# A change to a kernel

A Trainium2 kernel in raw Bass. Each change is traced through the code before it is run; then its result is given, and at the end why.

## The inputs

From the reference program:

~~~python
D_MODEL = 1024
BATCH = 1
SEQ = 512
DEPTH = 1
DEC_BATCH = 8
DEC_SEQ = 4
PAST_LEN = 256
PAGE_SIZE = 128
HEAD_DIM = 64
H_A = 6
H_B = 6
C_GROUPS = 4
C_GROUP_DIM = 64
W_A = H_A * HEAD_DIM
W_B = H_B * HEAD_DIM
W_C = C_GROUPS * C_GROUP_DIM
MIX_WIDTH = W_A + W_B + W_C
IN_WIDTH = 3 * W_A + 3 * W_B + 2 * W_C
MOBA_BLOCK = 256
MOBA_TOPK = 3
MOBA_QBLOCK = 64
SB_QBLOCK = 128
CHUNK = 128
D_FF = 4 * D_MODEL
DEEPNORM_ALPHA = (2 * DEPTH) ** 0.25
DEEPNORM_BETA = (8 * DEPTH) ** -0.25
LN_EPS = 1e-5
kernel_name = 'hymba_moba_stickbreak_gmlp_deepnorm_step'
_drawn_inputs = setup_inputs
def setup_inputs(seed: int = 0) -> dict:
    key = jax.random.key(seed)
    ks = jax.random.split(key, 24)
    n_pages = PAST_LEN // PAGE_SIZE
    n_used = DEC_BATCH * n_pages
    n_pool = n_used + n_used // 4
    f32 = jnp.float32
    nrm = lambda k, shape, s: jax.random.normal(k, shape, f32) * s
    cshape = (DEPTH, n_pool, PAGE_SIZE, H_A, HEAD_DIM)
    cshape_b = (DEPTH, n_pool, PAGE_SIZE, H_B, HEAD_DIM)
    page_table = jax.random.permutation(ks[6], n_pool)[:n_used].astype(jnp.int32).reshape(DEC_BATCH, n_pages)
    w_in = nrm(ks[7], (DEPTH, D_MODEL, IN_WIDTH), D_MODEL ** -0.5)
    col = jnp.arange(IN_WIDTH)
    is_value = ((col >= 2 * W_A) & (col < 3 * W_A)) | ((col >= 3 * W_A + 2 * W_B) & (col < 3 * W_A + 3 * W_B))
    w_in = w_in * jnp.where(is_value, DEEPNORM_BETA, 1.0).astype(f32)
    return {
        'x_prompt': nrm(ks[0], (BATCH, SEQ, D_MODEL), 1.0),
        'x_sample': nrm(ks[1], (DEC_BATCH, DEC_SEQ, D_MODEL), 1.0),
        'cache_k_a': nrm(ks[2], cshape, 1.0),
        'cache_v_a': nrm(ks[3], cshape, 1.0),
        'cache_k_b': nrm(ks[4], cshape_b, 1.0),
        'cache_v_b': nrm(ks[5], cshape_b, 1.0),
        'page_table': page_table,
        'ln_in_g': 1.0 + nrm(ks[8], (D_MODEL,), 0.02),
        'ln_in_b': nrm(ks[9], (D_MODEL,), 0.02),
        'w_in': w_in,
        'w_out': nrm(ks[10], (DEPTH, MIX_WIDTH, D_MODEL), MIX_WIDTH ** -0.5 * DEEPNORM_BETA),
        'w_spatial': nrm(ks[11], (DEPTH, C_GROUPS, CHUNK, CHUNK), CHUNK ** -0.5),
        'b_spatial': 1.0 + nrm(ks[12], (DEPTH, C_GROUPS, CHUNK), 0.1),
        'ln_c_g': 1.0 + nrm(ks[13], (DEPTH, C_GROUPS, C_GROUP_DIM), 0.02),
        'ln_c_b': nrm(ks[14], (DEPTH, C_GROUPS, C_GROUP_DIM), 0.02),
        'ln1_g': 1.0 + nrm(ks[15], (DEPTH, D_MODEL), 0.02),
        'ln1_b': nrm(ks[16], (DEPTH, D_MODEL), 0.02),
        'w_ff1': nrm(ks[17], (DEPTH, D_MODEL, D_FF), D_MODEL ** -0.5 * DEEPNORM_BETA),
        'w_ff2': nrm(ks[18], (DEPTH, D_FF, D_MODEL), D_FF ** -0.5 * DEEPNORM_BETA),
        'ln2_g': 1.0 + nrm(ks[19], (DEPTH, D_MODEL), 0.02),
        'ln2_b': nrm(ks[20], (DEPTH, D_MODEL), 0.02),
    }
def setup_inputs(seed=0):
    import zlib
    import numpy as np
    out = dict(_drawn_inputs(seed))
    spreads = {}
    factors = {'b_spatial': 2.86,
     'ln_c_b': 2.917,
     'ln1_g': 7.824,
     'ln1_b': 7.8,
     'ln2_g': 8.055,
     'ln2_b': 8.361}
    for name, (base, spread) in spreads.items():
        noise = np.random.default_rng([zlib.crc32(name.encode()), seed]).standard_normal(out[name].shape)
        drawn = base * np.exp(spread * noise) if base else spread * noise
        out[name] = __import__('jax').numpy.asarray(drawn.astype(out[name].dtype))
    for name, factor in factors.items():
        out[name] = (out[name] * factor).astype(out[name].dtype)
    return out
~~~

## The kernel

This version passes the check below. Parts that the changes do not touch are left out, as marked.

~~~python
from contextlib import ExitStack
import numpy as np
import concourse.bass as bass
from concourse import mybir
ALU = mybir.AluOpType
ACT = mybir.ActivationFunctionType
AX_X = mybir.AxisListType.X
F32 = mybir.dt.float32
F32R = mybir.dt.float32r
I32 = mybir.dt.int32
P = 128
D_MODEL = 1024
KT = D_MODEL // P
SEQ = 512
NB = 8
NQ = 4
NS = NB * NQ
T = SEQ + NS
HALF = T // 2
QT = SEQ // P
HD = 64
H = 6
PAIRS = H // 2
W_ATT = H * HD
GROUPS = 4
W_C = GROUPS * HD
PAST = 256
PAGE = 128
PAGES = PAST // PAGE
CHUNK = 128
# ... lines 31 to 36 left out
assert max(SEQ, PAST + NQ) <= 2 * MOBA_BLOCK and MOBA_TOPK >= 2
SLOPES = [0.25, 0.0625, 0.015625, 0.00390625, 0.5, 0.125]
NEG = -1e30
SK = PAST + NS
IN_UNITS = 22
OUT_UNITS = D_MODEL // P
FG = 4
NG = D_FF // (P * FG)
FF_UNITS = 2 * NG * FG
UNITS = IN_UNITS + OUT_UNITS + FF_UNITS
STAGE = 2
# ... lines 48 to 53 stand in the diff
    for name, cols in sizes:
        out[name] = (at, cols)
        at += cols
    return out, at
CONST, CONSTS = _pack(("ident", P), ("below_neg", P), ("upto", P), ("mean", P))
S_CONST, S_CONSTS = _pack(("s_bias", 2 * SK), ("s_neg", 2 * SK), ("s_head", W_ATT),
                          ("s_pick", 16), ("s_chunk", NS))
def hybrid_layer(nc, x_prompt, x_sample, weights, cache_k_a, cache_v_a, cache_k_b, cache_v_b,
# ... lines 62 to 67 left out
    x_rows = [x_prompt[0, t * P:(t + 1) * P, :] for t in range(QT)]
# ... lines 69 to 73 left out
    rows = [P] * QT + [NS]
    with ExitStack() as ctx:
        def sb(name, shape, dt=F32, to=None):
            return (to or ctx).enter_context(nc.sbuf_tensor(name, shape, dt))
        def sem(name):
            return ctx.enter_context(nc.semaphore(name))
        cst = sb("cst", [P, CONSTS])
        h_hi = sb("h_hi", [P, KT, T], F32R)
        h_lo = sb("h_lo", [P, KT, T], F32R)
        m_hi = sb("m_hi", [P, KT, T], F32R)
        m_lo = sb("m_lo", [P, KT, T], F32R)
        w_raw = sb("w_raw", [P, STAGE, KT * P])
        w_hi = sb("w_hi", [P, RING, KT * P], F32R)
# ... lines 87 to 92 stand in the diff
        id_r = sb("id_r", [P, P], F32R)
        below_r = sb("below_r", [P, P], F32R)
        early = ExitStack()
        s_cst = sb("s_cst", [P, S_CONSTS], to=early)
        sb_r = sb("sb_r", [P, 4, SK], F32R, to=early)
        k_t0 = sb("k_t0", [P, 2, PAGES, PAIRS, PAGE], to=early)
        ptab = sb("ptab", [1, NB * PAGES], I32, to=early)
        early.close()
        res = sb("res", [P, KT, T])
        ph = ExitStack()
        xin = sb("xin", [P, QT + 1, D_MODEL], to=ph)
        x_n = sb("x_n", [P, KT, T], to=ph)
# ... lines 105 to 108 left out
        x_rs = sb("x_rs", [P, QT + 1], to=ph)
        x_sh = sb("x_sh", [P, QT + 1], to=ph)
# ... lines 111 to 114 left out
        kv_new = [sb(f"kv_new{y}", [NS, 2, W_ATT], to=after_x) for y in range(2)]
# ... lines 116 to 139 left out
        v_pg = sb("v_pg", [P, 4, PAGES, W_ATT], to=sa)
        sw = [sb(f"sw{j}", [P, SK], to=sa) for j in range(2)]
        s_prob = sb("s_prob", [P, SK], to=sa)
        s_pt = sb("s_pt", [P, 3, P], to=sa)
        s_om = sb("s_om", [P, W_ATT], to=sa)
        s_st = sb("s_st", [P, 8], to=sa)
# ... lines 146 to 153 left out
        r_sum = sb("r_sum", [P, T], to=ff)
        sq_sum = sb("sq_sum", [P, T], to=ff)
# ... lines 156 to 158 left out
        wo_hi = sb("wo_hi", [P, OUT_UNITS - RING, KT * P], F32R, to=wo)
        wo_lo = sb("wo_lo", [P, OUT_UNITS - RING, KT * P], F32R, to=wo)
# ... lines 161 to 169 left out
        acc = ctx.enter_context(nc.psum_tensor("acc", [P, 4, 512], F32))
        s_bank = [ctx.enter_context(nc.psum_tensor(f"s_bank{j}", [P, 512], F32)) for j in range(2)]
        t_bank = ctx.enter_context(nc.psum_tensor("t_bank", [P, 512], F32))
        o_bank = ctx.enter_context(nc.psum_tensor("o_bank", [P, 512], F32))
        def c_(name, r=P, lo=0, hi=None):
            where, t = (CONST, cst) if name in CONST else (S_CONST, s_cst)
            at, n = where[name]
            return t[0:r, at + lo:at + (n if hi is None else hi)]
        def ident(r):
            return c_("ident", r, 0, r)
        x_loaded = [sem(f"x_loaded{t}") for t in range(QT + 1)]
        const_loaded = sem("const_loaded")
        x_rec, xn_even, xn_odd, hi_even, hi_odd, h_even, h_odd = (
            sem(n) for n in ("x_rec", "xn_even", "xn_odd", "hi_even", "hi_odd", "h_even", "h_odd"))
# ... lines 184 to 187 left out
        hi_done, lo_done = sem("hi_done"), sem("lo_done")
        half_done = sem("half_done")
        acc_act, acc_dve = sem("acc_act"), sem("acc_dve")
        x_stat, x_std, x_norm = sem("x_stat"), sem("x_std"), sem("x_norm")
# ... lines 192 to 202 left out
        o_ready, mhi_ready, m_ready = sem("o_ready"), sem("mhi_ready"), sem("m_ready")
        gelu_done, vt_ready, vt_read, v_chain, v_sq = sem("gelu_done"), sem("vt_ready"), sem("vt_read"), sem("v_chain"), sem("v_sq")
        mix_ready, mix_dve, mix_hi, mix_lo = sem("mix_ready"), sem("mix_dve"), sem("mix_hi"), sem("mix_lo")
# ... lines 206 to 212 left out
        st_pe, st_act, pv_pe, om_done, ot_pe, ot_hi, ot_lo = (sem(n) for n in ("st_pe", "st_act", "pv_pe", "om_done", "ot_pe", "ot_hi", "ot_lo"))
        r_ready, mean_pe, mean_sb, cent, sq_done, sq_pe, std_done, rstd_done = (sem(n) for n in ("r_ready", "mean_pe", "mean_sb", "cent", "sq_done", "sq_pe", "std_done", "rstd_done"))
        nrm, r_sums, sq_sums, h1_hi, h1_lo, res_a = (sem(n) for n in ("nrm", "r_sums", "sq_sums", "h1_hi", "h1_lo", "res_a"))
# ... lines 216 to 218 left out
        out_s = sem("out_s")
        d0, e4, y_rec = sem("d0"), sem("e4"), sem("y_rec")
        def x_rows_sb(t):
            return xin[0:rows[t], t, :]
# ... lines 223 to 228 stand in the diff
        def pt_bank(n):
            return t_bank[:, :] if n % 2 == 0 else acc[:, 2, :]
        def y_banks(t):
            return ((s_bank[0][:, :], s_bank[1][:, :]), (t_bank[:, :], o_bank[:, :]),
                    (acc[:, 0, :], acc[:, 1, :]), (acc[:, 2, :], acc[:, 3, :]))[t % 4]
        def keys_of(n):
            return k_t0[:, n % K_RING] if n % K_RING < 2 else k_t[:, n % K_RING - 2]
        def halves(hf):
            return slice(HALF * hf, HALF * (hf + 1))
# ... lines 238 to 241 left out
        MLP_TAIL = [("last", NG - 1)]
        UPS, DOWNS = FG, KT
        FF0 = IN_UNITS + OUT_UNITS
        def act_reads(n):
# ... lines 246 to 251 stand in the diff
            up = {"unit": FG, "tile": UPS, "act": UPS, "dve": UPS, "up": 1, "down": 0}
            down = {"unit": FG, "tile": DOWNS, "act": 0, "dve": 2 * DOWNS, "up": 0, "down": 1}
            before = [None]
            def run(c, segments):
# ... lines 256 to 260 left out
            c = run({"unit": FF0, "tile": FF0, "act": ACT0, "dve": DVE0, "up": 0, "down": 0}, MLP_HEAD)
            with eng.Fori(0, MLP_ROUNDS) as i:
                run({k: i * (2 * up[k] + 2 * down[k]) + c[k] for k in c}, MLP_BODY)
            run({k: c[k] + MLP_ROUNDS * (2 * up[k] + 2 * down[k]) for k in c}, MLP_TAIL)
# ... lines 265 to 274 stand in the diff
                    sp.wait_ge(lo_done, count)
                sp.dma_start(w_raw[:, slot, :], weights[u]).then_inc(w_loaded[slot], 16)
            def load_first(u):
                load_unit(u, u % STAGE, u - STAGE + 1 if u >= STAGE else None)
            def load_keys(n):
                y, b = divmod(n, NB)
                for pg in range(PAGES):
                    sp.dma_start(keys_of(n)[:, pg], key_pages[y][pages[PAGES * b + pg]]).then_inc(kp_loaded[n % K_RING], 16)
            for u in range(STAGE):
                load_first(u)
            sp.dma_start(cst[:, at + n:CONSTS], consts[:, at + n:CONSTS]).then_inc(const2_loaded, 16)
            sp.dma_start(dist[:, :], consts[:, CONSTS:CONSTS + SEQ]).then_inc(const2_loaded, 16)
            sp.dma_start(ptab[:, :], page_table.rearrange("(a b) p -> a (b p)", a=1)).then_inc(pt_loaded, 16)
            for u in range(STAGE, 8):
                load_first(u)
            sp.dma_start(s_cst[:, :], s_consts).then_inc(s_const_loaded, 16)
            sp.wait_ge(pt_loaded, 16)
# ... lines 292 to 297 left out
            sp.wait_ge(p_written, 8 * (2 * PAIRS - 1))
            sp.wait_ge(kv_t, 3 * (2 * PAIRS - 1))
            sp.wait_ge(z_copied, 2 * PAIRS - 1)
# ... lines 301 to 335 left out
            for t in range(QT + 1):
                dst = y_prompt[0, P * t:P * (t + 1), :] if t < QT else y_sample.rearrange("b t d -> (b t) d")
# ... lines 338 to 346 left out
        def _(pool):
# ... lines 348 to 397 left out
            for g in range(GROUPS):
                j, g2 = divmod(g, 2)
# ... lines 400 to 409 left out
            for u in range(IN_UNITS + RING, FF0):
                pool.wait_ge(hi_done, u + 1)
                pool.tensor_tensor(wo_lo[:, u - IN_UNITS - RING, :], w_raw[:, u % STAGE, :],
                                   wo_hi[:, u - IN_UNITS - RING, :].bitcast(F32), ALU.subtract).then_inc(lo_done, 1)
# ... lines 414 to 416 left out
            for k in range(KT):
                pool.tensor_scalar(res[:, k, :], res[:, k, :], lnp[:, 3, k:k + 1], ALPHA, ALU.add,
                                   ALU.mult).then_inc(res_a, 1)
# ... lines 420 to 428 left out
            for t in range(QT + 1):
                r = rows[t]
                pool.wait_ge(yt_read, 2 * t + 2)
                pool.tensor_tensor(y_n[0:r, t, 0:512], y_n[0:r, t, 0:512], ln2[0:r, 0, 0:512], ALU.mult).then_inc(y_g, 1)
                pool.wait_ge(y_g, t + 1)
                pool.tensor_tensor(y_n[0:r, t, 0:512], y_n[0:r, t, 0:512], ln2[0:r, 1, 0:512], ALU.add).then_inc(y_b, 1)
        @block.scalar
        def _(act):
            def hi_part(slot, stage, u, used, loaded):
                if used is not None:
                    act.wait_ge(half_done, used)
                act.wait_ge(w_loaded[stage], loaded)
                act.activation(w_hi[:, slot, :], w_raw[:, stage, :], ACT.Copy).then_inc(hi_done, 1)
# ... lines 442 to 459 stand in the diff
                for dst, src in zip((slice(0, SEQ), slice(SEQ, T)), xt_banks(k)):
                    act.activation(x_n[:, k, dst], src, ACT.Identity, bias=lnp[:, 1, k:k + 1],
                                   scale=lnp[:, 0, k:k + 1]).then_inc(xn_odd, 1)
                act.wait_ge(xn_odd, k + 1)
                act.activation(h_hi[:, k, :], x_n[:, k, :], ACT.Copy).then_inc(hi_odd, 1)
# ... lines 465 to 469 left out
            def read_half(u):
                i, j = divmod(u, 3)
                act.wait_ge(half_done, 2 * u + 1)
                src, scale = acc[:, 0, 0:HALF], 1.0
                if u >= 18:
                    act.activation(z_c[:, C_TILE[u - 18], 0:HALF], src, ACT.Copy).then_inc(acc_act, 1)
# ... lines 476 to 483 left out
                else:
                    act.activation(z_kv[i % 2][:, j - 1, 0:HALF], src, ACT.Copy).then_inc(acc_act, 1)
# ... lines 486 to 509 left out
            for n in range(ITEMS + 4):
# ... lines 511 to 513 left out
                if n < ITEMS and s < 2:
# ... lines 515 to 518 left out
                    dst = (k_tok, v_tok)[s][i % 2]
# ... lines 520 to 554 left out
            for j in range(2):
                act.activation(vt[:, 2 * j:2 * j + 2, :], acc[:, j, :], ACT.Copy).then_inc(vt_read, 1)
            act.wait_ge(vt_ready, 2)
            act.activation(vt[0:NS, QT, :], acc[0:NS, 0, 0:W_C], ACT.Copy).then_inc(vt_read, 1)
            act.wait_ge(acc_act, IN_UNITS)
            act.wait_ge(acc_dve, IN_UNITS)
# ... lines 561 to 565 left out
            act.activation(v_s[:, 2, :], v_s[:, 1, :], ACT.Sqrt, bias=eps[:, 0:1], scale=1.0 / HD).then_inc(v_sq, 1)
            for gi in range(1, 5):
                g = gi - 1
                y, grp = divmod(g, 2)
                if gi == 4:
                    act.wait_ge(v_chain, 8)
                    act.dma_start(v_c_sample.rearrange("l b t c -> (l b t) c"), vt[0:NS, QT, :]).then_inc(out_s, 16)
                    act.wait_ge(s_read, 6)
                    for yy in range(2):
                        for w in range(2):
                            act.dma_start(kv_sample[yy][w], kv_new[yy][:, w, :]).then_inc(out_s, 16)
                act.wait_ge(st_pe, g + 1)
                act.activation(s_pt[:, 0:2, :], o_bank[:, 0:2 * P], ACT.Copy).then_inc(st_act, 1)
                act.activation(s_pt[0:NS, 2, :], o_bank[0:NS, 2 * P:3 * P], ACT.Copy).then_inc(st_act, 1)
                if g < 3:
                    s_softmax(g + 1)
                if g == 2:
                    act.wait_ge(mix_dve, 4)
# ... lines 584 to 590 stand in the diff
            act.wait_ge(ot_lo, 4)
            act.wait_ge(mix_lo, 2)
            act.wait_ge(out_s, 16 * 5)
            for u in range(IN_UNITS + RING, FF0):
                act.wait_ge(w_loaded[u % STAGE], 16 * (u // STAGE + 1))
# ... lines 596 to 602 stand in the diff
            def mean_copy(hf):
                act.wait_ge(mean_pe, hf + 1)
                act.activation(mean_b[:, halves(hf)], s_bank[hf][:, 0:HALF], ACT.Copy).then_inc(mean_sb, 1)
            def squares(hf):
                for k in range(KT):
                    act.wait_ge(cent, KT * hf + k + 1)
                    if hf:
                        act.wait_ge(sq_sums, KT - 1)
                    act.activation(sq[:, k, :], res[:, k, halves(hf)], ACT.Square).then_inc(sq_done, 1)
            def std(hf):
                act.wait_ge(sq_pe, hf + 1)
                act.activation(sd_b[:, halves(hf)], (t_bank, o_bank)[hf][:, 0:HALF], ACT.Sqrt,
                               bias=eps[:, 0:1]).then_inc(std_done, 1)
            def affine(hf):
                for k in range(KT):
                    act.wait_ge(nrm, KT * hf + k + 1)
                    act.activation(h_hi[:, k, halves(hf)], res[:, k, halves(hf)], ACT.Identity,
                                   bias=lnp[:, 3, k:k + 1]).then_inc(h1_hi, 1)
# ... lines 621 to 628 left out
            def segment(kind, par, prev, c):
# ... lines 630 to 638 left out
                for j in range(FG):
# ... lines 640 to 650 left out
                    hi_part((FF0 + j) % RING, (FF0 + j) % STAGE, u + RING, c["tile"] * 2 + used,
                            c["unit"] * (16 // STAGE) + 16 * ((j + RING) // STAGE + 1))
            mlp(act, segment)
            for t in range(QT + 1):
                r = rows[t]
                act.wait_ge(y_c, 3 * (t + 1))
                act.activation(y_sd[0:r, t:t + 1], y_mv[0:r, t, 1:2], ACT.Sqrt, bias=eps[0:r, 0:1]).then_inc(y_std, 1)
                act.wait_ge(y_rec, 2 * (t + 1))
                for j in (1, 0):
                    act.activation(y_n[0:r, t, 512 * j:512 * (j + 1)], y_banks(t)[j][0:r, :], ACT.Identity,
# ... lines 661 to 683 stand in the diff
                dve.wait_ge(hi_odd, (k + 1) // 2)
                dve.tensor_tensor(h_lo[:, k, :], x_n[:, k, :], h_hi[:, k, :].bitcast(F32),
                                  ALU.subtract).then_inc(h_odd, 1)
            for k in range(0, KT, 2):
                dve.wait_ge(xt_ready, k + 1)
                for dst, src in zip((slice(0, SEQ), slice(SEQ, T)), xt_banks(k)):
                    dve.tensor_scalar(x_n[:, k, dst], src, lnp[:, 0, k:k + 1], lnp[:, 1, k:k + 1],
                                      ALU.mult, ALU.add).then_inc(xn_even, 1)
# ... lines 692 to 697 left out
            def read_half(u):
# ... lines 699 to 701 left out
                if u >= 18:
                    dve.tensor_copy(z_c[:, C_TILE[u - 18], HALF:T], src).then_inc(acc_dve, 1)
# ... lines 704 to 706 left out
                if j == 0:
# ... lines 708 to 710 left out
                    op.then_inc(acc_dve, 1)
# ... lines 712 to 789 left out
            dve.tensor_reduce(v_s[:, 1, :], vall, AX_X, ALU.add).then_inc(v_chain, 1)
# ... lines 791 to 793 left out
            dve.tensor_tensor(vg, vg, bc(3), ALU.mult).then_inc(v_chain, 1)
            tmp = vsq[:, :, :].rearrange("p t c -> p (t c)")
            def mix(j, cols, src, at, parts, width):
                done = 2 * (j + (2 if at >= 2 * SEQ else 0))
                n = parts * width
                tj = tmp[:, at:at + n].rearrange("p (c t) -> p c t", t=width)
                row = bsp[:, j, 0:width].rearrange("p (o t) -> p o t", o=1).to_broadcast([P, parts, width])
                dve.tensor_tensor(tj, src.rearrange("p (c t) -> p c t", t=width), row, ALU.add).then_inc(mix_dve, 1)
                dve.wait_ge(mix_dve, done + 1)
                dve.tensor_tensor(z_c[:, j, cols], z_c[:, j, cols], tmp[:, at:at + n], ALU.mult).then_inc(mix_dve, 1)
            def mix_rest(count, cols):
                dve.wait_ge(mix_hi, count)
                dve.tensor_tensor(m_lo[:, 6:8, cols], z_c[:, 0:2, cols], m_hi[:, 6:8, cols].bitcast(F32),
                                  ALU.subtract).then_inc(mix_lo, 1)
            for gi in range(1, 5):
                g = gi - 1
                y, grp = divmod(g, 2)
                if g == 0:
                    s_scale(0)
                    s_max(1)
                if g < 3:
                    s_scale(g + 1)
                if g == 2:
# ... lines 817 to 827 stand in the diff
                    for j, op in enumerate((ALU.mult, ALU.add)):
                        dve.wait_ge(v_chain, 6 + j)
                        row = lnc[:, j, :].rearrange("p (o c) -> p o c", o=1).to_broadcast([P, QT + 1, W_C])
                        dve.tensor_tensor(vt[:, :, :], vt[:, :, :], row, op).then_inc(v_chain, 1)
                if gi == 2:
                    dve.wait_ge(gelu_done, 2)
                    for j in range(2):
                        dve.wait_ge(mix_ready, j + 1)
                        mix(j, slice(0, SEQ), acc[:, j, :], SEQ * j, QT, CHUNK)
# ... lines 837 to 843 stand in the diff
                dve.wait_ge(mean_sb, hf + 1)
                for k in ks:
                    dve.tensor_tensor(res[:, k, halves(hf)], res[:, k, halves(hf)], mean_b[:, halves(hf)],
                                      ALU.subtract).then_inc(cent, 1)
            def normed(hf, k):
                dve.scalar_tensor_tensor(res[:, k, halves(hf)], res[:, k, halves(hf)], lnp[:, 2, k:k + 1],
                                         rstd_b[:, halves(hf)], ALU.mult, ALU.mult).then_inc(nrm, 1)
            def h1_rest(hf, k):
                dve.wait_ge(h1_hi, KT * hf + k + 1)
                dve.scalar_tensor_tensor(h_lo[:, k, halves(hf)], res[:, k, halves(hf)], lnp[:, 3, k:k + 1],
                                         h_hi[:, k, halves(hf)].bitcast(F32), ALU.add, ALU.subtract).then_inc(h1_lo, 1)
            def res_part(hf):
                return lambda k: res[:, k, halves(hf)]
            def sq_part(k):
                return sq[:, k, :]
            def add_up(total, part, hf, k, counter):
                if k == 0:
                    return
                if k > 1:
                    dve.wait_ge(counter, (KT - 1) * hf + k - 1)
                first = part(0) if k == 1 else total[:, halves(hf)]
# ... lines 865 to 894 stand in the diff
                if k < KT:
                    centre(1, range(k, k + 1))
                if k >= 2:
                    dve.wait_ge(sq_done, KT + k - 1)
                    add_up(sq_sum, sq_part, 1, k - 2, sq_sums)
            dve.wait_ge(std_done, 2)
            dve.reciprocal(rstd_b[:, halves(1)], sd_b[:, halves(1)]).then_inc(rstd_done, 1)
# ... lines 902 to 907 left out
            def up_tile(j, par, cols, sq_sem, sq_count, hi_sem, hi_count):
                dve.tensor_tensor(hid[:, j % 2, cols], relu[:, j, cols], relu[:, j, cols], ALU.mult).then_inc(sq_sem, 1)
                dve.wait_ge(sq_sem, sq_count)
                dve.tensor_copy(m_hi[:, FG * par + j, cols], hid[:, j % 2, cols]).then_inc(hi_sem, 1)
# ... lines 912 to 935 left out
            def segment(kind, par, prev, c):
# ... lines 937 to 950 left out
                elif kind == "up":
                    for j in range(UPS):
                        done = c["up"] * FG + (j + 1)
# ... lines 954 to 959 left out
                elif kind == "down":
                    for m in range(DOWNS):
                        for hf in range(2):
# ... lines 963 to 965 left out
                            dve.tensor_tensor(res[:, m, halves(hf)], res[:, m, halves(hf)],
                                              acc[:, 2 * (m % 2) + hf, 0:HALF], ALU.add).then_inc(acc_dve, 1)
                else:
                    for q in range(2 * DOWNS):
                        hf, m = divmod(q, DOWNS)
                        dve.wait_ge(half_done, c["tile"] * 2 + q + 1)
                        dve.tensor_tensor(res[:, m, halves(hf)], res[:, m, halves(hf)],
                                          acc[:, q % 4, 0:HALF], ALU.add).then_inc(acc_dve, 1)
# ... lines 974 to 991 left out
        def _(pe):
            def turn_x(k):
                if k >= 2:
                    pe.wait_ge((xn_even, xn_odd)[k % 2], 2 * (k // 2))
# ... lines 996 to 1005 stand in the diff
                turn_x(k)
            def product(wh, wl, slot, cols, hi, lo, ks, out, hf, part=slice(None)):
                work = [(k, pas) for k in range(len(ks)) for pas in range(3)]
                for k, pas in work[part]:
                    w = (wh, wh, wl)[pas]
                    x = (hi, lo, hi)[pas]
                    last = k == len(ks) - 1 and pas == 2
                    mm = pe.matmul(out, w[:, slot, cols(k)], x[:, ks[k], halves(hf)],
                                   start=(k == 0 and pas == 0), stop=last)
                    if last:
                        mm.then_inc(half_done, 1)
            def cols(k):
                return slice(P * k, P * (k + 1))
            def in_unit(u, c):
                if c == 0:
                    pe.wait_ge(lo_done, u + 1)
                    if u:
                        pe.wait_ge(acc_act, u)
                if c == 4 and u:
                    pe.wait_ge(acc_dve, u)
# ... lines 1026 to 1051 left out
            def turn_probs(n):
# ... lines 1053 to 1056 left out
                for kb in range(t + 1):
                    mm = pe.transpose(pt_bank(n)[:, P * kb:P * (kb + 1)], prob[:, n % 3, P * kb:P * (kb + 1)], ident(P))
                mm.then_inc(pt_ready, 1)
            def values(n):
# ... lines 1061 to 1066 left out
                for kb in range(t + 1):
                    for hh in range(2):
                        r = slice(HD * hh, HD * (hh + 1))
                        mm = pe.matmul(o_bank[r, P * t:P * (t + 1)], v_tok[i % 2][:, kb, r],
                                       prob_t[hh][:, t * (t + 1) // 2 + kb, :], start=(kb == 0), stop=(kb == t))
                mm.then_inc(o_ready, 1)
            def turn_kv(i, s):
# ... lines 1074 to 1081 left out
                if s < 2:
                    for t in range(QT):
                        mm = pe.transpose(acc[:, 3, P * t:P * (t + 1)], src[:, s, P * t:P * (t + 1)], ident(P))
                else:
                    for w in range(2):
                        mm = pe.transpose(acc[0:NS, 3, P * w:P * (w + 1)], src[:, w, SEQ:T], ident(P))
                mm.then_inc(kv_t, 1)
            fill = [(u, c) for u in range(3, IN_UNITS) for c in range(8)]
            for n in range(ITEMS + 4):
                i, s = divmod(n, 8)
                if n < ITEMS:
                    if s == 0:
                        pe.wait_ge(acc_act, 3 * i + 2)
                        pe.wait_ge(acc_dve, 3 * i + 2)
# ... lines 1096 to 1101 left out
                    in_unit(*uc)
                if n >= 4 and n % 2 == 0:
                    values(n - 3)
                if n < ITEMS and s < 3:
# ... lines 1106 to 1111 stand in the diff
            pe.wait_ge(acc_dve, IN_UNITS)
            for t in range(QT):
                for ct in range(2):
                    mm = pe.transpose(acc[:, t // 2, W_C * (t % 2) + P * ct:W_C * (t % 2) + P * (ct + 1)],
                                      z_c[:, 2 + ct, P * t:P * (t + 1)], ident(P))
            mm.then_inc(vt_ready, 1)
            def s_scores(gi):
                y, grp = divmod(gi, 2)
# ... lines 1120 to 1126 left out
                pe.matmul(t_bank[:, 0:SK], id_r[:, :], sb_r[:, gi, :], start=True, stop=False)
                for new in range(2):
                    for p in range(PAIRS):
                        for b4 in range(4):
                            out = t_bank[32 * b4:32 * (b4 + 1), PAST:SK] if new else t_bank[32 * b4:32 * (b4 + 1), 0:PAST]
                            keys = k_new[y][:, p, :] if new else keys_of(4 * gi + b4)[:, :, p, :]
                            mm = pe.matmul(out, qbd[y][:, 4 * grp + b4, p, :], keys, start=False,
                                           stop=(new == 1 and p == PAIRS - 1), tile_position=(0, 32 * b4))
                mm.then_inc(sc_pe, 1)
            def turn_s_probs(g):
                pe.wait_ge(sp_written, g + 1)
# ... lines 1138 to 1144 stand in the diff
            def s_values(g):
                y = g // 2
                pe.wait_ge(st_act, 2 * (g + 1))
                if g:
                    pe.wait_ge(om_done, g)
                for pg in range(PAGES + 1):
                    for b4 in range(4):
                        if pg == 0:
# ... lines 1153 to 1168 stand in the diff
                pe.wait_ge(v_chain, 8)
                pe.wait_ge(vt_read, 3)
                pe.wait_ge(wsp_ready, 2 * GROUPS)
                for j in range(2):
                    for ch in range(QT):
                        for g2 in range(2):
                            g = 2 * j + g2
                            mm = pe.matmul(acc[HD * g2:HD * (g2 + 1), j, CHUNK * ch:CHUNK * (ch + 1)],
# ... lines 1177 to 1237 stand in the diff
                        acc[:, 2 * (j % 2) + hf, 0:HALF], hf, part)
            def down_half(j, mj, par, out, hf):
                product(w_hi, w_lo, (FF0 + j) % RING, lambda f: slice(2 * P * f + P * mj, 2 * P * f + P * (mj + 1)),
                        m_hi, m_lo, [FG * par + f for f in range(FG)], out, hf)
            def segment(kind, par, prev, c):
                first = (0, 2) if prev == "down" else (1, 1)
                if kind == "up" and prev is None:
                    for hf in range(2):
                        for j in range(UPS):
# ... lines 1247 to 1253 stand in the diff
                                for kk in range(KT):
                                    pe.wait_ge(h1_lo, KT * hf + kk + 1)
                                    up_half(j, hf, slice(3 * kk, 3 * kk + 3))
                                    if hf == 0 and kk == 5:
                                        mean_step(1)
                            elif hf == 0 and j == 2:
                                up_half(j, hf, slice(0, 18))
                                var_step(1)
                                up_half(j, hf, slice(18, 24))
                            else:
                                up_half(j, hf)
                elif kind == "up":
                    for j in range(UPS):
                        pe.wait_ge(lo_done, c["unit"] + (j + 1))
                        a, d = (j - 1, j - 1) if j else (-first[0], -first[1])
                        pe.wait_ge(acc_act, c["act"] + a)
                        pe.wait_ge(acc_dve, c["dve"] + d)
                        for hf in range(2):
                            up_half(j, hf)
                elif kind == "down":
                    pe.wait_ge(hid_lo, (c["down"] + 1) * FG)
                    for j in range(FG):
                        pe.wait_ge(lo_done, c["unit"] + (j + 1))
                        for mj in range(2):
# ... lines 1278 to 1280 left out
                            pe.wait_ge(acc_dve, c["dve"] + d)
# ... lines 1282 to 1293 left out
            def turn_stream(t):
# ... lines 1295 to 1301 left out
                for m in range(KT):
                    mm = pe.transpose(y_banks(t)[m // 4][0:r, P * (m % 4):P * (m % 4 + 1)],
# ... lines 1304 to 1341 left out
def split_units(w_in, w_out, w_ff1, w_ff2):
# ... lines 1343 to 1352 left out
    def down(g):
        rows = w_ff2[P * FG * g:P * FG * (g + 1)]
# ... lines 1355 to 1399 left out
~~~

## The check

Each version is built for the chip and then run in the instruction-level simulator with its race detector on. The run must end, and the outputs must be finite and agree with the reference within bounds. A version can fail by a data race, a semaphore race, a deadlock, NaN or inf, wrong values, a read of memory that it has not written, or a refusal by the build. The simulator fills memory that was never written with NaN and refuses most reads of bytes that still belong to an earlier tile.

## Change 1, to the kernel above

~~~diff
--- before.py
+++ after.py
@@ -48,6 +48,7 @@
 RING = 4
 ITEMS = 2 * PAIRS * QT * 2
 K_RING = 7
+X_ORDER = (QT, *range(QT))
 C_TILE = (2, 3, 0, 1)
 def _pack(*sizes):
     at, out = 0, {}
@@ -87,6 +88,7 @@
         w_lo = sb("w_lo", [P, RING, KT * P], F32R)
         lnp = sb("lnp", [P, 4, KT])
         eps = sb("eps", [P, 1])
+        warm = sb("warm", [P, 1])
         qbd = [sb(f"qbd{y}", [P, NB, PAIRS, 32]) for y in range(2)]
         dist_r = sb("dist_r", [P, SEQ], F32R)
         sid_r = sb("sid_r", [P, H, P], F32R)
@@ -223,6 +225,8 @@
         def xt_banks(k):
             a, b = ((acc[:, 2, :], acc[:, 3, :]), (t_bank[:, :], o_bank[:, :]))[k % 2]
             return a[:, 0:SEQ], b[:, 0:NS]
+        def out_bank(q):
+            return acc[:, (q + 2) % 4, 0:HALF]
         def item(n):
             i, s = divmod(n, 8)
             return i, s, s // 2, s % 2, P * (s // 2 + 1)
@@ -246,6 +250,8 @@
             return min(n, IN_UNITS)
         def dve_reads(n):
             return min(n, IN_UNITS) + 2 * max(0, n - IN_UNITS)
+        OUT_ORDER = [(0, m) for m in range(RING)] + [(1, 0)] + [(0, m) for m in range(RING, KT)] \
+            + [(1, m) for m in range(1, KT)]
         ACT0, DVE0 = act_reads(FF0), dve_reads(FF0)
         DVE_END = DVE0 + NG * (UPS + 2 * DOWNS)
         def mlp(eng, segment):
@@ -265,10 +271,11 @@
         @block.sync
         def _(sp):
             at, n = CONST["ident"]
-            sp.dma_start(x_rows_sb(0), x_rows[0]).then_inc(x_loaded[0], 16)
+            for t in X_ORDER[:2]:
+                sp.dma_start(x_rows_sb(t), x_rows[t]).then_inc(x_loaded[t], 16)
             sp.dma_start(cst[:, at:at + n], consts[:, at:at + n]).then_inc(const_loaded, 16)
             sp.dma_start(lnp[:, :, :], ln_cols).then_inc(const_loaded, 16)
-            for t in range(1, QT + 1):
+            for t in X_ORDER[2:]:
                 sp.dma_start(x_rows_sb(t), x_rows[t]).then_inc(x_loaded[t], 16)
             def load_unit(u, slot, count):
                 if count is not None:
@@ -442,18 +449,21 @@
             def hi_unit(u):
                 hi_part(u % RING, u % STAGE, u, 2 * (u - RING + 1) if u >= RING else None, 16 * (u // STAGE + 1))
             act.wait_ge(init, 1)
-            for t in range(QT + 2):
-                if t <= QT:
+            act.activation(warm[:, :], eps[:, :], ACT.Sqrt)
+            for o in range(QT + 2):
+                if o <= QT:
+                    t = X_ORDER[o]
                     r = rows[t]
-                    act.wait_ge(x_stat, 3 * (t + 1))
+                    act.wait_ge(x_stat, 3 * (o + 1))
                     act.activation(x_sd[0:r, t:t + 1], x_mv[0:r, t, 1:2], ACT.Sqrt, bias=eps[0:r, 0:1]).then_inc(x_std, 1)
-                if t == QT:
+                if o == QT:
                     hi_unit(0)
-                if t:
-                    r = rows[t - 1]
-                    act.wait_ge(x_rec, 2 * t)
-                    act.activation(xin[0:r, t - 1, :], xin[0:r, t - 1, :], ACT.Identity, bias=x_sh[0:r, t - 1:t],
-                                   scale=x_rs[0:r, t - 1:t]).then_inc(x_norm, 1)
+                if o:
+                    t = X_ORDER[o - 1]
+                    r = rows[t]
+                    act.wait_ge(x_rec, 2 * o)
+                    act.activation(xin[0:r, t, :], xin[0:r, t, :], ACT.Identity, bias=x_sh[0:r, t:t + 1],
+                                   scale=x_rs[0:r, t:t + 1]).then_inc(x_norm, 1)
             act.wait_ge(const_loaded, 32)
             for k in range(1, KT, 2):
                 act.wait_ge(xt_ready, k + 1)
@@ -584,7 +594,7 @@
                     act.activation(m_hi[:, 6:8, 0:SEQ], z_c[:, 0:2, 0:SEQ], ACT.Copy).then_inc(mix_hi, 1)
                 act.wait_ge(ot_pe, g + 1)
                 act.activation(m_hi[:, 3 * y:3 * y + 3, SEQ + 16 * grp:SEQ + 16 * (grp + 1)],
-                               o_bank[:, 0:48].rearrange("p (t c) -> p t c", c=16), ACT.Copy).then_inc(ot_hi, 1)
+                               s_bank[1][:, 0:48].rearrange("p (t c) -> p t c", c=16), ACT.Copy).then_inc(ot_hi, 1)
                 if gi == 3:
                     act.wait_ge(mix_dve, 8)
                     act.activation(m_hi[:, 6:8, SEQ:T], z_c[:, 0:2, SEQ:T], ACT.Copy).then_inc(mix_hi, 1)
@@ -596,7 +606,7 @@
                 act.activation(wo_hi[:, u - IN_UNITS - RING, :], w_raw[:, u % STAGE, :], ACT.Copy).then_inc(hi_done, 1)
             def hi_ff(j):
                 u = FF0 + j
-                hi_part(u % RING, u % STAGE, u, 2 * IN_UNITS + KT + j + 1, 16 * (u // STAGE + 1))
+                hi_part(u % RING, u % STAGE, u, 2 * IN_UNITS + OUT_ORDER.index((1, j)) + 1, 16 * (u // STAGE + 1))
             def relu_half(j, c):
                 act.wait_ge(half_done, 2 * c["tile"] + j + 1)
                 act.activation(relu[:, j, 0:HALF], acc[:, 2 * (j % 2), 0:HALF], ACT.Relu).then_inc(acc_act, 1)
@@ -661,23 +671,24 @@
                                    bias=y_sh[0:r, t:t + 1], scale=y_rs[0:r, t:t + 1]).then_inc(yt_read, 1)
         @block.vector
         def _(dve):
-            def x_scale(t):
+            def x_scale(o):
+                t = X_ORDER[o]
                 r = rows[t]
-                dve.wait_ge(x_std, t + 1)
+                dve.wait_ge(x_std, o + 1)
                 dve.reciprocal(x_rs[0:r, t:t + 1], x_sd[0:r, t:t + 1]).then_inc(x_rec, 1)
-                dve.wait_ge(x_rec, 2 * t + 1)
+                dve.wait_ge(x_rec, 2 * o + 1)
                 dve.scalar_tensor_tensor(x_sh[0:r, t:t + 1], x_mv[0:r, t, 0:1], -1.0, x_rs[0:r, t:t + 1],
                                          ALU.mult, ALU.mult).then_inc(x_rec, 1)
-            for t in range(QT + 1):
+            for o, t in enumerate(X_ORDER):
                 r = rows[t]
                 dve.wait_ge(x_loaded[t], 16)
                 for j in range(2):
                     dve.bn_stats(x_st[0:r, t, 6 * j:6 * j + 6],
                                  xin[0:r, t, 512 * j:512 * (j + 1)]).then_inc(x_stat, 1)
-                dve.wait_ge(x_stat, 3 * t + 2)
+                dve.wait_ge(x_stat, 3 * o + 2)
                 dve.bn_aggr(x_mv[0:r, t, :], x_st[0:r, t, :]).then_inc(x_stat, 1)
-                if t:
-                    x_scale(t - 1)
+                if o:
+                    x_scale(o - 1)
             x_scale(QT)
             dve.wait_ge(const_loaded, 32)
             def x_odd(k):
@@ -817,11 +828,11 @@
                     mix_rest(1, slice(0, SEQ))
                 dve.wait_ge(pv_pe, g + 1)
                 dve.wait_ge(s_scaled, g + 1)
-                dve.scalar_tensor_tensor(s_om[:, :], acc[:, 2, 0:W_ATT], s_st[:, 4 * g + 3:4 * g + 4] if y == 0 else 1.0,
+                dve.scalar_tensor_tensor(s_om[:, :], s_bank[0][:, 0:W_ATT], s_st[:, 4 * g + 3:4 * g + 4] if y == 0 else 1.0,
                                          c_("s_head"), ALU.mult, ALU.mult).then_inc(om_done, 1)
                 dve.wait_ge(ot_hi, g + 1)
                 dst = slice(SEQ + 16 * grp, SEQ + 16 * (grp + 1))
-                dve.tensor_tensor(m_lo[:, 3 * y:3 * y + 3, dst], o_bank[:, 0:48].rearrange("p (t c) -> p t c", c=16),
+                dve.tensor_tensor(m_lo[:, 3 * y:3 * y + 3, dst], s_bank[1][:, 0:48].rearrange("p (t c) -> p t c", c=16),
                                   m_hi[:, 3 * y:3 * y + 3, dst].bitcast(F32), ALU.subtract).then_inc(ot_lo, 1)
                 if gi == 1:
                     dve.wait_ge(g_loaded, 16 * (3 + GROUPS + NB))
@@ -837,7 +848,7 @@
                 if gi == 3:
                     dve.wait_ge(mix_ready, 3)
                     for j in range(2):
-                        mix(j, slice(SEQ, T), acc[:, 0, NS * j:NS * (j + 1)], 2 * SEQ + NS * j, NB, NQ)
+                        mix(j, slice(SEQ, T), s_bank[1][:, 64 + NS * j:64 + NS * (j + 1)], 2 * SEQ + NS * j, NB, NQ)
                 if gi == 3:
                     mix_rest(2, slice(SEQ, T))
             def centre(hf, ks):
@@ -865,30 +876,29 @@
                 dve.tensor_tensor(total[:, halves(hf)], first, part(k), ALU.add).then_inc(counter, 1)
             dve.wait_ge(out_s, 16 * 5)
             dve.wait_ge(ot_lo, 4)
-            for q in range(2 * KT):
-                hf, m = divmod(q, KT)
+            for q, (hf, m) in enumerate(OUT_ORDER):
                 if hf == 0:
                     dve.tensor_tensor(res[:, m, :], h_hi[:, m, :].bitcast(F32), h_lo[:, m, :].bitcast(F32),
                                       ALU.add).then_inc(stream, 1)
                     dve.wait_ge(stream, m + 1)
                 dve.wait_ge(half_done, 2 * IN_UNITS + q + 1)
                 dve.scalar_tensor_tensor(res[:, m, halves(hf)], res[:, m, halves(hf)], ALPHA,
-                                         acc[:, q % 4, 0:HALF], ALU.mult, ALU.add).then_inc(acc_dve, 1)
+                                         out_bank(q), ALU.mult, ALU.add).then_inc(acc_dve, 1)
                 dve.wait_ge(acc_dve, IN_UNITS + q + 1)
                 add_up(r_sum, res_part(hf), hf, m, r_sums)
-                if q == KT:
+                if q == KT + 1:
                     centre(0, range(KT))
-                if q == KT + 1:
+                if q == KT + 2:
                     for k in range(KT):
                         dve.wait_ge(sq_done, k + 1)
                         add_up(sq_sum, sq_part, 0, k, sq_sums)
-                if q == KT + 3:
+                if q == KT + 4:
                     dve.wait_ge(std_done, 1)
                     dve.reciprocal(rstd_b[:, halves(0)], sd_b[:, halves(0)]).then_inc(rstd_done, 1)
                     dve.wait_ge(rstd_done, 1)
                     for k in range(KT):
                         normed(0, k)
-                if q == KT + 5:
+                if q == KT + 6:
                     for k in range(KT):
                         h1_rest(0, k)
             for k in range(KT + 2):
@@ -996,10 +1006,8 @@
                 main, rest = xt_banks(k)
                 for t in range(QT):
                     if k == 0:
-                        pe.wait_ge(x_norm, t + 1)
+                        pe.wait_ge(x_norm, X_ORDER.index(t) + 1)
                     pe.transpose(main[:, P * t:P * (t + 1)], xin[:, t, P * k:P * (k + 1)], ident(P))
-                if k == 0:
-                    pe.wait_ge(x_norm, QT + 1)
                 pe.transpose(rest, xin[0:NS, QT, P * k:P * (k + 1)], ident(NS)).then_inc(xt_ready, 1)
             pe.wait_ge(const_loaded, 32)
             for k in range(6):
@@ -1106,6 +1114,24 @@
                     turn_kv(i, s)
                 for uc in fill[3 * n + 2:3 * n + 3]:
                     in_unit(*uc)
+            def out_half(q, ks=range(KT)):
+                hf, m = OUT_ORDER[q]
+                if ks[0] == 0:
+                    pe.wait_ge(lo_done, IN_UNITS + m + 1)
+                    if q >= 4:
+                        pe.wait_ge(acc_dve, IN_UNITS + q - 3)
+                wh, wl, slot = (w_hi, w_lo, (IN_UNITS + m) % RING) if m < RING else (wo_hi, wo_lo, m - RING)
+                product(wh, wl, slot, cols, m_hi, m_lo, range(KT), out_bank(q), hf,
+                        slice(3 * ks[0], 3 * (ks[-1] + 1)))
+            def over_partitions(hf, bank, total, ready, done):
+                pe.wait_ge(ready, (KT - 1) * (hf + 1))
+                pe.matmul(bank[:, 0:HALF], c_("mean"), total[:, halves(hf)], start=True, stop=True).then_inc(done, 1)
+            def mean_step(hf):
+                over_partitions(hf, s_bank[hf], r_sum, r_sums, mean_pe)
+            def var_step(hf):
+                over_partitions(hf, (t_bank, o_bank)[hf], sq_sum, sq_sums, sq_pe)
+            pe.wait_ge(m_ready, 5)
+            out_half(0, range(0, 3))
             pe.wait_ge(m_ready, 6)
             pe.wait_ge(gelu_done, 1)
             pe.wait_ge(acc_act, IN_UNITS)
@@ -1138,7 +1164,7 @@
                 if g >= 2:
                     pe.wait_ge(s_scaled, g + 1)
                 if g:
-                    pe.wait_ge(ot_lo, g)
+                    pe.wait_ge(st_act, 2 * g)
                 pe.transpose(o_bank[:, 0:P], s_prob[:, 0:P], ident(P))
                 pe.transpose(o_bank[:, P:2 * P], s_prob[:, P:2 * P], ident(P))
                 pe.transpose(o_bank[0:NS, 2 * P:3 * P], s_prob[:, 2 * P:SK], ident(P)).then_inc(st_pe, 1)
@@ -1153,16 +1179,20 @@
                             pe.wait_ge(vp_loaded[b4], 16 * PAGES * (g + 1))
                         r = slice(32 * b4, 32 * (b4 + 1))
                         if pg < PAGES:
-                            pe.matmul(acc[r, 2, 0:W_ATT], s_pt[:, pg, r], v_pg[:, b4, pg, :], start=(pg == 0),
+                            pe.matmul(s_bank[0][r, 0:W_ATT], s_pt[:, pg, r], v_pg[:, b4, pg, :], start=(pg == 0),
                                       stop=False, tile_position=(0, 32 * b4))
                         else:
-                            mm = pe.matmul(acc[r, 2, 0:W_ATT], s_pt[0:NS, 2, r], kv_new[y][:, 1, :], start=False,
+                            mm = pe.matmul(s_bank[0][r, 0:W_ATT], s_pt[0:NS, 2, r], kv_new[y][:, 1, :], start=False,
                                            stop=True, tile_position=(0, 32 * b4))
                 mm.then_inc(pv_pe, 1)
             def s_pick(g):
                 pe.wait_ge(om_done, g + 1)
+                if g:
+                    pe.wait_ge(ot_lo, g)
+                if g == 3:
+                    pe.wait_ge(mix_dve, 8)
                 for p in range(PAIRS):
-                    mm = pe.matmul(o_bank[:, 16 * p:16 * (p + 1)], s_om[:, P * p:P * (p + 1)], c_("s_pick"),
+                    mm = pe.matmul(s_bank[1][:, 16 * p:16 * (p + 1)], s_om[:, P * p:P * (p + 1)], c_("s_pick"),
                                    start=True, stop=True)
                 mm.then_inc(ot_pe, 1)
             def mix_rows():
@@ -1177,61 +1207,50 @@
                                            vt[:, ch, HD * g:HD * (g + 1)], wsp[:, g, :], start=True, stop=True)
                     mm.then_inc(mix_ready, 1)
             def mix_samples():
-                pe.wait_ge(mix_dve, 4)
+                pe.wait_ge(vt_read, 3)
+                pe.wait_ge(ot_lo, 3)
                 for j in range(2):
                     for g2 in range(2):
                         g = 2 * j + g2
-                        mm = pe.matmul(acc[HD * g2:HD * (g2 + 1), 0, NS * j:NS * (j + 1)],
+                        mm = pe.matmul(s_bank[1][HD * g2:HD * (g2 + 1), 64 + NS * j:64 + NS * (j + 1)],
                                        vt[0:NS, QT, HD * g:HD * (g + 1)], wbd[:, g, :], start=True, stop=True)
                 mm.then_inc(mix_ready, 1)
+            out_half(0, range(3, 6))
             pe.wait_ge(vt_read, 1)
             for ct in range(2):
                 mm = pe.transpose(acc[0:NS, 0, P * ct:P * (ct + 1)], z_c[:, 2 + ct, SEQ:T], ident(P))
             mm.then_inc(vt_ready, 1)
             s_scores(0)
+            out_half(1, range(0, 4))
+            turn_s_probs(0)
+            out_half(1, range(4, 6))
             for g in range(3):
-                turn_s_probs(g)
                 s_scores(g + 1)
                 s_values(g)
                 if g == 1:
                     mix_rows()
+                if g == 2:
+                    pe.wait_ge(mix_lo, 1)
+                    out_half(0, range(6, KT))
+                turn_s_probs(g + 1)
                 s_pick(g)
-                if g == 2:
-                    mix_samples()
-            K_ORDER = (0, 1, 2, 6, 7, 3, 4, 5)
-            EARLY = 3 * K_ORDER.index(3)
-            def out_half(q, part=slice(None)):
-                hf, m = divmod(q, KT)
-                if not part.start:
-                    pe.wait_ge(lo_done, IN_UNITS + m + 1)
-                    if q >= 4:
-                        pe.wait_ge(acc_dve, IN_UNITS + q - 3)
-                wh, wl, slot = (w_hi, w_lo, (IN_UNITS + m) % RING) if m < RING else (wo_hi, wo_lo, m - RING)
-                product(wh, wl, slot, lambda k: cols(K_ORDER[k]), m_hi, m_lo, K_ORDER, acc[:, q % 4, 0:HALF], hf, part)
-            def over_partitions(hf, bank, total, ready, done):
-                pe.wait_ge(ready, (KT - 1) * (hf + 1))
-                pe.matmul(bank[:, 0:HALF], c_("mean"), total[:, halves(hf)], start=True, stop=True).then_inc(done, 1)
-            def mean_step(hf):
-                over_partitions(hf, s_bank[hf], r_sum, r_sums, mean_pe)
-            def var_step(hf):
-                over_partitions(hf, (t_bank, o_bank)[hf], sq_sum, sq_sums, sq_pe)
-            turn_s_probs(3)
-            pe.wait_ge(mix_lo, 2)
-            out_half(0, slice(None, EARLY))
+            out_half(1, range(6, KT))
+            mix_samples()
+            pe.wait_ge(mix_dve, 4)
+            out_half(2)
             s_values(3)
-            out_half(1, slice(None, EARLY))
+            out_half(3)
             s_pick(3)
             pe.wait_ge(ot_lo, 4)
-            out_half(0, slice(EARLY, 3 * KT))
-            out_half(1, slice(EARLY, 3 * KT))
-            for q in range(2, 2 * KT):
-                if q == KT + 3:
-                    out_half(q, slice(0, 12))
+            pe.wait_ge(mix_lo, 2)
+            for q in range(4, 2 * KT):
+                if q == KT + 4:
+                    out_half(q, range(0, 4))
                     var_step(0)
-                    out_half(q, slice(12, 3 * KT))
+                    out_half(q, range(4, KT))
                 else:
                     out_half(q)
-                if q == KT:
+                if q == KT + 1:
                     mean_step(0)
             def up_half(j, hf, part=slice(None)):
                 product(w_hi, w_lo, (FF0 + j) % RING, cols, h_hi, h_lo, range(KT),
@@ -1247,7 +1266,7 @@
                             if hf == 0:
                                 pe.wait_ge(lo_done, c["unit"] + j + 1)
                             if j < 2:
-                                pe.wait_ge(acc_dve, c["dve"] - (3 - 2 * j - hf))
+                                pe.wait_ge(acc_dve, c["dve"] - (1 if j + hf == 0 else 0))
                             else:
                                 pe.wait_ge(*((acc_act, c["act"] + j - 1) if hf == 0 else (acc_dve, c["dve"] + j - 1)))
                             if j == 0:
~~~

### Trace

1. Hunks in order.
- `X_ORDER = (4,0,1,2,3)`; new `[P,1]` tile `warm`.
- `out_bank(q)` = `acc[:, (q+2)%4, 0:HALF]`.
- `OUT_ORDER`: q0-3 = (0,0..3), q4 = (1,0), q5-8 = (0,4..7), q9-15 = (1,1..7).
- SP loads x in `X_ORDER`.
- ACT: added Sqrt of `eps` into `warm`; x loop counts `x_stat`, `x_rec` by o.
- ACT reads picked samples from `s_bank[1][:, 0:48]`.
- `hi_ff` waits `half_done` by `OUT_ORDER.index((1,j))`.
- DVE x loop by o.
- DVE reads `s_bank[0]` (`s_om`), `s_bank[1][0:48]`, `s_bank[1][64:128]` (sample mix).
- DVE output loop follows `OUT_ORDER`; LN1 steps shift by one q.
- PE `turn_x` waits by `X_ORDER.index`; the last `x_norm` wait goes.
- PE: `out_half` takes k ranges; `out_half(0, 0..2)` issued after `m_ready>=5`.
- `turn_s_probs` waits `st_act>=2g` instead of `ot_lo>=g`.
- `s_values` writes `s_bank[0]`; `s_pick` writes `s_bank[1]`, with new `ot_lo`, `mix_dve` waits.
- `mix_samples` writes `s_bank[1][64:128]`, waits `vt_read>=3`, `ot_lo>=3`; PE sample phase reordered.
- First up segment: `acc_dve` wait becomes dve-1 or dve.

2. x order. DVE adds 3 to `x_stat` per o; ACT waits 3(o+1). `x_rec` gains 2 per `x_scale(o)`; ACT waits 2o for tile `X_ORDER[o-1]`. The final `x_scale(QT)` now means o=4, tile 3, waiting `x_std>=5`. PE for t=0 waits `x_norm>=2`, t=3 waits 5; tile 4 is normalised first and is covered by 5. `warm` follows `act.wait_ge(init, 1)`, the wait the `eps` bias already uses; nothing reads it. Closed.

3. Early `acc[:,2]` write (q=0, `out_half(0, range(0,3))`). Bank 2 is `pt_bank(n)` for odd n; bank 3 belongs to `turn_kv`. `values(n-3)` runs at even n, so on odd items, one per pair: `o_ready` and plausibly `m_ready` count per head pair i, 6 in all. `m_ready>=5` covers k=0..2 (i=0..2). The last `values` is issued before this point, and the wait that orders it behind ACT's read of `pt_bank(47)` is in lines 1061-1066, left out. `lo_done>=23` depends on `half_done` of unit 18, already issued. Not decidable further.

4. Open groups in banks 2 and 3. q=0 is split 0..2, 3..5, 6..7; q=1 in bank 3 is split 0..3, 4..5, 6..7. Does another `start=True` hit those banks between? The vt transposes use `acc[:, t//2]`, banks 0, 1; `mix_rows` uses j=0,1; `s_values` has left bank 2. The Trainium skill, PSUM — Partial Sum Buffer, says a first matmul clears bits only in its own bank. Groups stay intact. Columns 0:272 hold prompt tokens only, so sample writes to `m_hi`/`m_lo` at 512:544 do not overlap. k=3..5 follows `m_ready>=6`; k=6,7 follows `mix_lo>=1`.

5. Deadlock in the sample loop? PE order: scores0, turn0, scores1, values0, turn1, pick0, scores2, values1, mix_rows, turn2, pick1, scores3, values2, wait `mix_lo>=1`, turn3, pick2.
- `mix_rows` needs `v_chain>=8`: DVE gi=1, after `ot_hi>=1`, from pick0, already issued.
- turn2 waits `s_scaled>=3`: DVE `s_scale(2)` at the head of g=1, before `pv_pe>=2`. `sp_written>=3` comes from `s_softmax(2)` in ACT g=1, before its `ot_pe>=2` wait.
- `mix_lo>=1`: DVE gi=2 mix needs `ot_hi>=2` (pick1 issued), `mix_dve` reaches 4; ACT g=2 waits `st_pe>=3` (turn2), runs `s_softmax(3)` (scores3 issued), copies `m_hi`; DVE g=2 runs `s_scale(3)`, then `mix_rest(1)`. All precede PE's wait.
- turn3 needs `s_scaled>=4`, given at that head. pick2 needs `om_done>=3`, from values2.
- pick3 needs `mix_dve>=8`, from `mix_samples`, issued earlier. No cycle among printed lines.

6. `o_bank` and `s_pt`. turn(g) overwrites `o_bank`; its only readers now are the two `s_pt` copies, `st_act>=2g`. ACT rewrites `s_pt` after `st_pe>=g+1`; turn(g) is issued after values(g-1), and the Trainium skill, TensorE: Matmul & The Clock Gate, states matmuls complete in program order. `s_prob` is rewritten by softmax(g+1) after ACT's `st_pe>=g+1` wait. Ordered.

7. `s_bank[0]`. values(g) waits `om_done>=g` behind the DVE read; DVE reads after `pv_pe`. For g=0 the earlier user is the attention score phase; `m_ready>=6` lies downstream of ACT's reads of the last item's scores. `s_scores` writes `t_bank`. Whether `s_softmax` or `s_scale` touch `s_bank` is left out; printed lines show only `t_bank` for sample scores. DVE overwrites `s_om` at g after waiting `ot_hi>=g`, which follows pick(g-1). Holds.

8. `s_bank[1]`. pick(g) waits `ot_lo>=g`; `ot_lo` follows `ot_hi`, so both readers of 0:48 are done. `mix_samples` shares the bank: `ot_lo>=3` closes pick2's readers. DVE reads 64:128 after `mix_ready>=3`; ACT's next read needs `ot_pe>=4`, and pick3 waits `mix_dve>=8`. Columns end at 128. `mean_step(1)` comes far after `ot_lo>=4`. No two engines share the bank unordered.

9. Banks 0, 1 for q=2, 3. `mix_rows` overwrote them after `vt_read>=3`; DVE reads finish at `mix_dve=4`, which PE waits for before `out_half(2)`. q=4 (bank 2) waits `acc_dve>=23`, the read of q=0; q=15 waits 34, the read of q=11. q=4 is half 1 and sits behind `ot_lo>=4`, `mix_lo>=2`.

10. Weights m=4..7. ACT writes `wo_hi` only after `ot_lo>=4`, `mix_lo>=2`, `out_s`. q≤4 use ring slots (units 22..25, slots 2,3,0,1), `lo_done` up to 26; q5 is first to need 27. Where ACT and Pool issue units 23..25 is left out; the earlier kernel needed units 22, 23 around turn3, now unit 23 is needed after scores0 and 25 before pick3. Unit 25 waits `half_done>=44`, available after the in-projection. If these hi copies sit with `read_half` before line 554, nothing blocks; the printed 567-590 loop holds no `hi_unit`, and line 594 starts at unit 26, so they precede it.

11. `hi_ff(j)`: unit 30+j takes slot (2+j)%4, that of unit 22+j, last read at (1,j). `half_done` completes in q order 0,1,2,...: q0 ends at 45. j=0 waits 49, j=1 54, j=3 56. Correct.

12. DVE output loop. `stream>=m+1` counts half-0 trips in m order; (1,0) follows (0,0). `add_up` at q4 has k=0 and returns, so `r_sums` is 7 after q8, and half 1 k=2 waits 8. `mean_step(0)` follows q9 on PE; `centre(0)` at q=9 waits `mean_sb`. `var_step(0)` inside q12 needs `sq_sums>=7` from DVE q=10; reciprocal at q=12 needs `std_done`. PE q13 waits `acc_dve>=32` (q9). No cycle.

13. First up segment. dve = DVE0 = 22+16 = 38. Banks: q12→2, q13→3, q14→0, q15→1. hf0 j0 writes bank 0: needs q14, 37, given. hf0 j1 writes bank 2, waits 38. hf1 j0 bank 1 needs 38. Sufficient; the wait at DVE q15 itself is on `half_done`.

14. No printed line yields a fault. The riskiest new accesses are `mix_samples` into `s_bank[1]`, closed by `pe.wait_ge(ot_lo, 3)` and `pe.wait_ge(mix_dve, 8)`, and the early bank-2 write, whose ordering rests on left-out lines; a race there is the residual risk. The forecast is a pass.

Verdict before the run: it passes the check (chance of passing: 66 in 100).

### Result

The version passed the check.

## Why change 1 passed

A near version failed with a data race:

~~~text
PsumBankConflict: PSUM bank conflict (core 0): Activation READ(s_bank1) and the earlier PE WRITE(s_bank1) both use PSUM bank 5, partitions 0-31, and nothing orders them: the earlier instruction is PE instruction #1720 and engine Activation is only synchronized with PE instructions through #1717.
Prior Instruction I-5343 :  PE Matmult out=[dt.float32@s_bank1_set+96:[[512, 64], [1, 32]]] in=[dt.float32@wbd_set+64:[[128, 32], [1, 32]], dt.float32@vt_set+1152:[[1280, 32], [1, 64]]] start_tensor_calc=True stop_tensor_calc=True tile_size=(32, 64) tile_position=(0, 0) 
[cut]
~~~

From that version to this one:

~~~diff
--- before.py
+++ after.py
@@ -1190,4 +1190,6 @@
                 if g:
                     pe.wait_ge(ot_lo, g)
+                if g == 3:
+                    pe.wait_ge(mix_dve, 8)
                 for p in range(PAIRS):
                     mm = pe.matmul(s_bank[1][:, 16 * p:16 * (p + 1)], s_om[:, P * p:P * (p + 1)], c_("s_pick"),
@@ -1207,4 +1209,5 @@
             def mix_samples():
                 pe.wait_ge(vt_read, 3)
+                pe.wait_ge(ot_lo, 3)
                 for j in range(2):
                     for g2 in range(2):
@@ -1232,6 +1235,6 @@
                 turn_s_probs(g + 1)
                 s_pick(g)
+            out_half(1, range(6, KT))
             mix_samples()
-            out_half(1, range(6, KT))
             pe.wait_ge(mix_dve, 4)
             out_half(2)
~~~

The tightest place is `s_bank[1]`, which this change makes hold two things: picked samples in 0:48 and the sample mix in 64:128. The Trainium skill, PSUM — Partial Sum Buffer, states the rule: two engines on one bank and quadrant collide even at disjoint columns, so the guard goes by bank, not address.

`mix_samples` follows `s_pick(2)` on PE, and ACT reads 0:48 as soon as `ot_pe` reaches 3. Without `pe.wait_ge(ot_lo, 3)` the mix matmuls write the bank while that read may run. The near version shows this: the prior instruction I-5343 writes `s_bank1_set+96` (64 + 32, j=1) from `wbd` and `vt`, a `mix_samples` matmul, and ACT is synchronized with PE only through #1717, short of #1720. The operand `vt_set+1152` (4·256 + 128) marks g=2, the third matmul of `mix_samples`. In that version `mix_samples` directly follows `s_pick(2)`, so #1717, three instructions earlier, fits the last matmul of `s_pick(2)`, and the reader is the `m_hi` copy behind `ot_pe>=3`. With the wait, the matmuls start only after `ot_lo` reaches 3, which DVE raises after `dve.wait_ge(ot_hi, g + 1)`, so both readers of 0:48 are done.

`pe.wait_ge(mix_dve, 8)` in `s_pick(3)` keeps that write behind DVE's reads of 64:128; its removal alone was not run. The pass is a simulator result and settles nothing about the chip.

The trace in hindsight. The forecast was right. Step 8 decided it, naming both `ot_lo>=3` before `mix_samples` and `mix_dve>=8` before pick3. Step 3 miscounts `o_ready`: `values` runs at every even n from 4 to 50 and raises it each time, 24 in all, not 6; the forecast did not rest on that count. Steps 3, 7 and 10 rested on left-out lines: ACT's last read of `pt_bank` before the early bank-2 write, the earlier users of `s_bank[0]`, and the place of the hi copies for units 23..25. The `x_scale(QT)`, `hi_ff` and `acc_dve` counts recount as written (49, 54, 56; 37, 38). The pass settles those three doubts for the simulator only.

To carry over. When a change moves a second matmul result into a PSUM bank that ACT or DVE already reads, check each PE write against every reader of that bank, in both directions, even where the columns are disjoint.
